# A change to a kernel

A Trainium2 kernel in Tile for eight cores. Each change is traced through the code before it is run; then its result is given, and at the end why.

## The inputs

From the reference program:

~~~python
D_MODEL = 2048
BATCH = 1
SEQ = 256
DEPTH = 2
CHUNK = 64
N_MEM = 256
N_BRANCH = 4
BRANCH_WIDTH = D_MODEL // 4
HEAD_DIM = 128
N_HEADS = BRANCH_WIDTH // HEAD_DIM
IDX_HEADS = 8
IDX_DIM = 64
TOPK_MAX = 256
Q_BLOCK = 128
ROPE_BASE = 10000.0
EPS = 1e-6
W = BRANCH_WIDTH
SPLIT_SIZES = (W, W, W, W, IDX_HEADS * IDX_DIM, IDX_DIM, IDX_HEADS,
               W, W, W, W,
               W, W, W, W,
               W, W,
               N_BRANCH * D_MODEL)
IN_WIDTH = sum(SPLIT_SIZES)
kernel_name = 'hybrid_dsa_retnet_hgrn2_gated_block'
_drawn_inputs = setup_float32
def setup_float32(seed: int = 0) -> dict:
    key = jax.random.key(0)
    ks = jax.random.split(key, 12)
    x = jax.random.normal(ks[0], (BATCH, SEQ, D_MODEL), jnp.float32)
    mem = jax.random.normal(ks[1], (BATCH, N_MEM, D_MODEL), jnp.float32)
    norm_g = 1.0 + 0.02 * jax.random.normal(ks[2], (DEPTH, D_MODEL), jnp.float32)
    w_in = jax.random.normal(ks[3], (DEPTH, D_MODEL, IN_WIDTH), jnp.float32) * D_MODEL ** -0.5
    qk_norm_g = 1.0 + 0.02 * jax.random.normal(ks[4], (DEPTH, 4, HEAD_DIM), jnp.float32)
    ret_norm_g = 1.0 + 0.02 * jax.random.normal(ks[5], (DEPTH, N_HEADS, HEAD_DIM), jnp.float32)
    hgrn_norm_g = 1.0 + 0.02 * jax.random.normal(ks[6], (DEPTH, N_HEADS, HEAD_DIM), jnp.float32)
    lb_logits = 0.5 * jax.random.normal(ks[7], (DEPTH, N_HEADS, HEAD_DIM), jnp.float32)
    w_mem_kv = jax.random.normal(ks[8], (DEPTH, D_MODEL, 2 * W), jnp.float32) * D_MODEL ** -0.5
    w_branch = jax.random.normal(ks[9], (DEPTH, N_BRANCH, W, D_MODEL), jnp.float32) * W ** -0.5
    w_out = jax.random.normal(ks[10], (DEPTH, D_MODEL, D_MODEL), jnp.float32) * D_MODEL ** -0.5
    return {'x': x, 'mem': mem, 'norm_g': norm_g, 'w_in': w_in, 'qk_norm_g': qk_norm_g,
            'ret_norm_g': ret_norm_g, 'hgrn_norm_g': hgrn_norm_g, 'lb_logits': lb_logits,
            'w_mem_kv': w_mem_kv, 'w_branch': w_branch, 'w_out': w_out}
def setup_float32(seed=0):
    import zlib
    import numpy as np
    out = dict(_drawn_inputs(seed))
    spreads = {}
    factors = {'qk_norm_g': 8.0, 'ret_norm_g': 5.241, 'hgrn_norm_g': 5.611}
    for name, (base, spread) in spreads.items():
        noise = np.random.default_rng([zlib.crc32(name.encode()), seed]).standard_normal(out[name].shape)
        drawn = base * np.exp(spread * noise) if base else spread * noise
        out[name] = jnp.asarray(drawn.astype(out[name].dtype))
    for name, factor in factors.items():
        out[name] = (out[name] * factor).astype(out[name].dtype)
    return out
def setup_inputs():
    return {k: jnp.asarray(v).astype(jnp.bfloat16) for k, v in setup_float32(0).items()}
~~~

## The kernel

This version passes the check below. Parts that the changes do not touch are left out, as marked.

~~~python
import itertools
import numpy as np
import concourse.bass as bass
from concourse import mybir
BF = mybir.dt.bfloat16
F32 = mybir.dt.float32
U16 = mybir.dt.uint16
ALU = mybir.AluOpType
ACT = mybir.ActivationFunctionType
AX = mybir.AxisListType
GRP = [list(range(8))]
EPS = 1e-6
# ... lines 13 to 17 left out
def _consts():
# ... lines 19 to 23 left out
    lg = np.log1p(-np.exp2(-5.0 - np.arange(4)))
    ch = t // 64
    dec = np.exp(lg[:, None, None] * np.abs(t[:, None] - t[None, :])) * (ch[None, :] <= ch[:, None])[None]
# ... lines 27 to 44 left out
    vis = np.zeros((4, 64, 256), np.float32)
    for c in range(4):
        vis[c, :, (c + 1) * 64:] = NEG
    return cs, dpack, masks, cpk, vis
def kernel(tc, ins, outs):
# ... lines 50 to 56 left out
    c_vis = nc.inline_tensor(vis_np.astype(ml_dtypes.bfloat16), name="c_vis")
    c_idb = nc.inline_tensor(np.eye(128).astype(ml_dtypes.bfloat16), name="c_idb")
    x, mem, norm_g, w_in = ins["x"], ins["mem"], ins["norm_g"], ins["w_in"]
    qk_g, ret_g, hgrn_g, lbl = ins["qk_norm_g"], ins["ret_norm_g"], ins["hgrn_norm_g"], ins["lb_logits"]
    w_mkv, w_br, w_out = ins["w_mem_kv"], ins["w_branch"], ins["w_out"]
    out = outs[0]
# ... lines 63 to 69 stand in the diff
        return f"{p}{cnt[0]}"
    def after(ld, ev):
        tc.add_manual_dep(ld.ins, ev.ins.name,
                          mybir.DependencyInfo(mybir.DependencyClass.Sync, mybir.DependencyReason.DATA), reason="load order")
    with tc.sbuf_pool(name="sb", bufs=1) as sb, tc.sbuf_pool(name="wk", bufs=1) as wk, \
            tc.psum_pool(name="ps", bufs=8) as ps, tc.manual_schedule(engines={ET.PE, ET.SP, ET.DVE, ET.Pool, ET.Activation}):
        def T(shape, dt, name=None):
            return sb.tile(shape, dt, name=name or nm("t"))
        cur = [wk]
        def S(shape, dt, tag):
            return cur[0].tile(shape, dt, tag=tag, name=nm("w"))
        def TT(shape, dt, tag):
            return sb.tile(shape, dt, tag=tag, name=nm("z"))
        def bank(dt=F32):
            return ps.tile([128, 512 if dt == F32 else 1024], dt, tag="b", name=nm("p"))
        v, a, pe, g = nc.vector, nc.scalar, nc.tensor, nc.gpsimd
        wu = [T([128, 16, 256], BF, f"wu{j}") for j in range(4)]
        wi_ = T([128, 16, 584], BF, "wix")
# ... lines 88 to 90 left out
        def wl_(l):
            return w_in[l].rearrange("(k p) c -> p k c", p=128)
# ... lines 93 to 96 left out
        def load(dst, src, parts, depth=3):
            first = None
            n_ = 16 // parts
            for i in range(parts):
                d = nc.sync.dma_start(out=dst[:, i * n_:(i + 1) * n_, :], in_=src[:, i * n_:(i + 1) * n_, :])
                first = first or d
                if len(chain) >= depth:
                    after(d, chain[-depth])
                chain.append(d)
            return first
        def load_u(l, s_):
            off = base + 512 * is_c + 512 if s_ else base
            return load(wu[s_], wl_(l)[:, :, bass.ds(off, 256)], 2)
        def load_w(l, n, s_):
# ... lines 111 to 113 left out
            else:
                src, off = wl_(l), BASE[n] + 512 * (1 if n == 2 and s_ == 2 else s_)
            return load(wu[s_], src[:, :, bass.ds(hp * 256 + off, 256)], 2)
# ... lines 117 to 123 stand in the diff
            return load(wb, w_br[l].rearrange("n (h p) c -> p (n h) c", p=128)[:, :, bass.ds(pid * 256, 256)], 2)
        def load_out(l):
            return load(wo, w_out[l].rearrange("(k p) c -> p k c", p=128)[:, :, bass.ds(pid * 256, 256)], 2)
        xt = TT([128, 2, 2048], BF, "sh8")
        for c in range(4):
            nc.sync.dma_start(out=xt[:, :, c * 512:(c + 1) * 512],
                              in_=x[0].rearrange("(t p) d -> p t d", p=128)[:, :, c * 512:(c + 1) * 512])
        idb = T([128, 128], BF, "idb")
        g.dma_start(out=idb[:], in_=c_idb[:, :])
# ... lines 133 to 136 left out
        memt = TT([128, 2, 2048], BF, "oall")
        load_u(0, 0)
        pre = list(chain)
# ... lines 140 to 146 stand in the diff
        mt = cx[:, 0:1024].rearrange("p (a b) -> p a b", a=8)
        idf = T([128, 128], F32, "idf")
        ones_b = T([128, 128], BF, "ones_b")
# ... lines 150 to 154 left out
        cols = T([128, 64], F32, "cols")
        def rsq(out_ap, in_ap, n):
            g.tensor_tensor(out_ap, in_ap, nhalf[:, 0:n], ALU.pow)
# ... lines 158 to 164 stand in the diff
        rcol = T([128, 2], F32, "rcol")
        rc2 = T([128, 2], F32, "rc2")
        rrow = T([128, 256], F32, "rrow")
        xo_t = T([128, 2, 256], BF, "xo_t")
        def consts():
            g.dma_start(out=rows2[0:8, :], in_=ret_g[:, :, :].rearrange("l j p -> (l j) p"))
# ... lines 171 to 197 stand in the diff
        def stats_a(ss):
            v.tensor_scalar(ss, ss, 1.0 / 2048, EPS, ALU.mult, ALU.add)
            rsq(rcol[:], ss, 2)
        dgs = []
        def stats_b():
            dgs.clear()
            for t in range(2):
                dg = S([128, 128], F32, f"dg{t}")
                v.tensor_scalar(dg[:], idf[:], rcol[:, t:t + 1], None, ALU.mult)
                dgs.append(dg)
            v.tensor_tensor(rc2[:], rcol[:], rcol[:], ALU.mult)
        def stats_c():
            pb = bank()
            for t in range(2):
                pe.matmul(pb[:, t * 128:(t + 1) * 128], ones_f[:], dgs[t][:], start=True, stop=True)
            v.tensor_copy(rrow[:], pb[:, 0:256])
        lbc = T([128, 2], F32, "lbc")
        fa = [T([128, 2], F32, f"fa{l}") for l in range(2)]
        fb = [T([128, 2], F32, f"fb{l}") for l in range(2)]
        gqk = T([128, 4], F32, "gqk")
# ... lines 218 to 224 stand in the diff
                v.tensor_scalar(lbc[:], lbc[:], 0.5, 0.5, ALU.mult, ALU.add)
                v.memset(fa[0][:], 0.5)
                v.memset(fb[0][:], 0.5)
                v.tensor_scalar(fb[1][:], lbc[:], -0.5, 0.5, ALU.mult, ALU.add)
                v.tensor_scalar(fa[1][:], lbc[:], 0.5, 0.5, ALU.mult, ALU.add)
            if n in (0, 3):
                for l in range(2):
                    for b in range(2):
                        v.scalar_tensor_tensor(gqk[:, 2 * l + b:2 * l + b + 1], cols[:, 32 + 4 * l + 2 * b:33 + 4 * l + 2 * b],
                                               float(128 ** -0.5), cols[:, 33 + 4 * l + 2 * b:34 + 4 * l + 2 * b], ALU.mult, ALU.mult)
            else:
                for l in range(2):
                    w_ = n - 1
                    v.tensor_scalar(hgc[:, w_ * 4 + l * 2:w_ * 4 + l * 2 + 2],
                                    cols[:, bass.ds(hp * 2 + (40 + 8 * w_ + 4 * l), 2)], 0.5, None, ALU.mult)
        mask = T([64, 8, 256], BF, "mask")
# ... lines 241 to 251 left out
        ssall = T([128, 8, 2], F32, "ssall")
        s1_ = T([128, 2], F32, "s1_")
# ... lines 254 to 260 stand in the diff
            def send_mask(self):
                inc = self.cc.remote_dma_broadcast_einops(mask[:], mk[:], remote_sem=self.s_mk, repeat="R p f -> S p R f")
                self.cc.wait_inc(self.s_mk, inc, acquire=[mask[:]])
            def dummy(self):
                if self.has:
                    if self.l == 0:
                        g.memset(kso[:], 0.0)
# ... lines 268 to 294 stand in the diff
                for j in range(4):
                    for k in range(16):
                        r = pe.matmul(pq[:, j * 128:(j + 1) * 128], wi_[:, k, j * 128:(j + 1) * 128], rhs[k],
                                      start=(k == 0), stop=(k == 15))
                for k in range(16):
                    pe.matmul(pw8[0:8, 0:128], wi_[:, k, 576:584], rhs[k], start=(k == 0), stop=(k == 15))
                stats_c()
                qs = S([128, 4, 64], F32, "qs")
                pqv = pq[:].rearrange("p (j h q) -> p j h q", j=4, h=2)
                ws = S([8, 64], F32, "ws")
                a.copy(ws[:], pw8[0:8, 64:128])
                a.copy(qs[:], pqv[:, :, 1, :])
                v.tensor_tensor(ws[:], ws[:], pw8[0:8, 0:64], ALU.add)
                wd = S([8, 8, 64], F32, "wd")
                v.tensor_tensor(wd[:], bd, ws[:].unsqueeze(1).to_broadcast([8, 8, 64]), ALU.mult)
                v.tensor_tensor(qs[:], qs[:], pqv[:, :, 0, :], ALU.add)
                self.qs, self.wd = qs, wd
            def scores(self):
                qs = self.qs
                pw = bank()
                pe.matmul(pw[:, 0:512], ones_f[0:8, :], self.wd[:].rearrange("p a b -> p (a b)"), start=True, stop=True)
# ... lines 316 to 326 stand in the diff
                                           wib[:, b * 256:(b + 1) * 256].unsqueeze(1).to_broadcast([128, 2, 256]),
                                           ALU.max, ALU.mult)
                sc = S([128, 2, 64], F32, "sc")
                v.tensor_reduce(sc[:], rel[:].rearrange("p s (h q) -> p s q h", h=8), axis=AX.X, op=ALU.add)
                for st in range(2):
                    v.tensor_scalar(sc[:, st, :], sc[:, st, :], rcol[:, st:st + 1], None, ALU.mult)
                self.sc = sc
            def topk(self):
                pt = bank()
# ... lines 336 to 342 stand in the diff
                    v.match_replace(tk[:], m8[:], tk[:], GONE)
                v.tensor_scalar(mk[:], tk[:], -2e38, NEG, ALU.is_gt, ALU.mult)
                self.send_mask()
                self.ld3(g.memset(tick[:], 0.0))
        def units(pb, lhs, l, j, mode):
            for t in range(2):
                for i, k in enumerate(KO[l]):
                    if mode:
                        pe.matmul(pb[:, t * 256:(t + 1) * 256], lhs(k)[:, t * 128:(t + 1) * 128], wu[j][:, k, :],
# ... lines 352 to 354 left out
        def ptok_half(pb, lhs, l, j, t):
            for i, k in enumerate(KO[l]):
                r = pe.matmul(pb[:, t * 256:(t + 1) * 256], lhs(k)[:, t * 128:(t + 1) * 128], wu[j][:, k, :],
                              start=(i == 0), stop=(i == 15))
            return r
        def ptr_half(pb, rhs, l, j, hh):
            for i, k in enumerate(KO[l]):
# ... lines 362 to 367 stand in the diff
            if ld:
                ld(ev)
            ptok_half(pb, lhs, l, j, 1)
            return pb
        def ptr(rhs, l, j, ld=None):
            pb = bank()
            ev = ptr_half(pb, rhs, l, j, 0)
            if ld:
                ld(ev)
            ptr_half(pb, rhs, l, j, 1)
            return pb
# ... lines 379 to 381 left out
        def tokscale(out_t, pb):
            for t in range(2):
                a.activation(out_t[:, t, :], pb[:, t * 256:(t + 1) * 256], ACT.Copy, scale=rcol[:, t:t + 1])
        def headnorm(pb, scaled, mid=None):
            ss = S([128, 4], F32, nm("ss"))
            for t in range(2):
                for hh in range(2):
                    sl = pb[:, t * 256 + hh * 128: t * 256 + hh * 128 + 128]
                    i = 2 * t + hh
                    if scaled:
                        a.activation(S([128, 128], BF, "jk")[:], sl, ACT.Square, scale=rcol[:, t:t + 1], accum_out=ss[:, i:i + 1])
                    else:
                        a.activation(S([128, 128], BF, "jk")[:], sl, ACT.Square, accum_out=ss[:, i:i + 1])
            v.tensor_scalar(ss[:], ss[:], 1.0 / 128, EPS, ALU.mult, ALU.add)
# ... lines 396 to 408 left out
        def silu2(zr, tag="th"):
            th = S([128, 512], F32, tag)
            a.activation(th[:], zr, ACT.Tanh, scale=0.5)
            v.scalar_tensor_tensor(th[:], th[:], 1.0, zr, ALU.add, ALU.mult)
            return th
        def gate_fill(l):
            xk = XH(l)
            for n in range(4):
                for ct in range(2):
                    pb = bank()
                    for k in range(16):
                        pe.matmul(pb[:, 0:256], wg[n][:, k, ct * 128:(ct + 1) * 128], xk(k), start=(k == 0), stop=(k == 15))
# ... lines 421 to 424 left out
                    a.activation(gate[:, ct, n, :], gt[:], ACT.Tanh, scale=0.5)
        def stats1(l):
            if l == 0:
                for t in range(2):
                    a.activation(gate[:].rearrange("p a b c -> p (a b c)"), xt[:, t, :], ACT.Square, accum_out=ssq0[:, t:t + 1])
                stats_a(ssq0[:])
            else:
                v.tensor_reduce(s1_[:], ssall[:].rearrange("p r t -> p t r"), axis=AX.X, op=ALU.add)
                stats_a(s1_[:])
        def attn(l, is_mem, ix, fill, send_y, ld):
            xk = XH(l)
            ml = lambda k: memT[:, k, :]
            gi = 2 * l + (1 if is_mem else 0)
# ... lines 438 to 440 left out
            vs = S([128, 2, 256], BF, "vs")
# ... lines 442 to 445 left out
            def qprep(pq):
                a.activation(sq[:], pq[:], ACT.Square)
# ... lines 448 to 454 stand in the diff
                        v.tensor_scalar(kn[:, t, hh * 128:(hh + 1) * 128], pk[:, t * 256 + hh * 128: t * 256 + hh * 128 + 128],
                                        rk[:, 2 * t + hh:2 * t + hh + 1], None, ALU.mult)
                return kn
            def zfin(pz):
                zr = S([128, 512], F32, "zr")
                rowscale(zr[:].rearrange("p (h t) -> p h t", h=2), pz)
                return silu2(zr[:])
            def ktrans(kn):
                pkT = bank()
                transpose4(pkT, 0, kn, idf[:])
                a.copy(kh[:], pkT[:])
                v.tensor_tensor(kl[:], pkT[:], kh[:], ALU.subtract)
            def qscale():
                pss = bank()
                for t in range(2):
                    for hh in range(2):
                        pe.matmul(pss[:, 2 * t + hh:2 * t + hh + 1], sq[:, hh * 256 + t * 128: hh * 256 + t * 128 + 128],
                                  ones_b[:, 0:1], start=True, stop=True)
                v.tensor_tensor(rqv, pss[:, 0:4].rearrange("p (t h) -> p t h", t=2),
                                rc2[:].unsqueeze(2).to_broadcast([128, 2, 2]), ALU.mult)
# ... lines 475 to 525 stand in the diff
                for t in range(2):
                    o_ = lgt[:, t * 256:(t + 1) * 256]
                    qc = slice(hh * 256 + t * 128, hh * 256 + t * 128 + 128)
                    kc = slice(hh * 256, (hh + 1) * 256)
                    pe.matmul(o_, qh[:, qc], kh[:, kc], start=(t == 0), stop=False)
                    pe.matmul(o_, qh[:, qc], kl[:, kc], start=False, stop=False)
# ... lines 532 to 542 stand in the diff
                lgt = lg[hh]
                nm_ = S([128, 2], F32, f"nmx{hh}")
# ... lines 545 to 548 left out
                for t in range(2):
                    a.activation(p_[:, t, :], lgt[:, t * 256:(t + 1) * 256], ACT.Exp, bias=nm_[:, t:t + 1],
                                 scale=rq[:, 2 * t + hh:2 * t + hh + 1], accum_out=rs[:, t:t + 1])
                ps_.append((p_, rs))
            for hh in range(2):
                p_, rs = ps_[hh]
# ... lines 555 to 561 stand in the diff
                pT = bank(BF)
                for st in range(2):
                    for t in range(2):
                        pe.transpose(pT[:, st * 256 + t * 128: st * 256 + t * 128 + 128],
                                     p_[:, t, st * 128:(st + 1) * 128], idb[:])
                s_ = S([128, 512], BF, ("qh", "ql")[hh])
                a.copy(s_[:], pT[:, 0:512])
                pTs.append(s_)
            for hh in range(2):
                po = bank()
                for st in range(2):
                    pe.matmul(po[:, 0:256], vs[:, st, hh * 128:(hh + 1) * 128], pTs[hh][:, st * 256:(st + 1) * 256],
                              start=(st == 0), stop=(st == 1))
                v.scalar_tensor_tensor(yT[:, hh, :], po[:, 0:256], 0.5, sz[:, hh * 256:(hh + 1) * 256],
                                       ALU.mult, ALU.mult)
            send_y()
        def zprep(pz, tag="th"):
            zr = S([128, 512], F32, "zr")
            tokscale(zr[:].rearrange("p (t c) -> p t c", t=2), pz)
            return silu2(zr[:], tag)
        def lin_tail(l, po, sz, gcol, fill, send_y):
            u = S([128, 512], F32, "zr")
            r = headnorm(po, False, lambda: v.tensor_tensor(u[:], po[:], sz[:], ALU.mult))
# ... lines 585 to 589 left out
            fill(4)
            pt = bank(BF)
            transpose4(pt, 0, yt, idb[:])
            for hh in range(2):
                v.tensor_scalar(yT[:, hh, :], pt[:, hh * 256:(hh + 1) * 256], hgc[:, gcol + hh:gcol + hh + 1], None, ALU.mult)
# ... lines 595 to 603 stand in the diff
                ev = e[:].rearrange("p t (h f d) -> p t h f d", h=2, f=2)
                r = S([128, 2, 256], BF, "rp" + w_)
# ... lines 606 to 612 left out
                v.tensor_tensor(rv[:, :, :, 0, :], m1[:], m2[:], ALU.subtract)
# ... lines 614 to 617 left out
                v.tensor_tensor(rv[:, :, :, 1, :], m3[:], m4[:], ALU.add)
                return r
            qr = rope(pq, "q")
            pk = bank()
            ptok_half(pk, xk, l, 1, 0)
            ix.scores()
            ptok_half(pk, xk, l, 1, 1)
            ix.topk()
            kr = rope(pk, "k")
            pv = ptok(xk, l, 2)
            vs = S([128, 2, 256], BF, "vs")
            tokscale(vs, pv)
            pz = ptok(xk, l, 3)
            sz = zprep(pz, "req")
            fill(2)
            pt = bank(BF)
            transpose4(pt, 0, qr, idb[:])
            transpose4(pt, 512, kr, idb[:])
            qT = S([128, 512], BF, "qT")
            kT = S([128, 512], BF, "kT")
            v.tensor_copy(qT[:], pt[:, 0:512])
            a.copy(kT[:], pt[:, 512:1024])
            fill(4)
            sT = []
            for hh in range(2):
                p_ = bank()
# ... lines 644 to 649 left out
            fill(4)
            po = bank()
            for t in range(2):
                for hh in range(2):
                    o_ = po[:, t * 256 + hh * 128: t * 256 + hh * 128 + 128]
                    pe.matmul(o_, sT[hh][:, t * 128:(t + 1) * 128], vs[:, 0, hh * 128:(hh + 1) * 128], start=True, stop=(t == 0))
                    if t == 1:
                        pe.matmul(o_, sT[hh][:, 256:384], vs[:, 1, hh * 128:(hh + 1) * 128], start=False, stop=True)
# ... lines 658 to 666 stand in the diff
            a.activation(fr[:], fr[:], ACT.Tanh, scale=0.5)
            for hh in range(2):
                v.tensor_scalar(fr[:, hh, :], fr[:, hh, :], fb[l][:, hh:hh + 1], fa[l][:, hh:hh + 1], ALU.mult, ALU.add)
# ... lines 670 to 673 left out
            v.tensor_scalar(C32[:], fr[:], -1.0, 1.0, ALU.mult, ALU.add)
            rowscale(A32[:], pq)
            a.copy(C[:], C32[:])
            a.copy(A[:], A32[:])
# ... lines 678 to 680 left out
            pi = bank()
            pz = bank()
            vs = S([128, 2, 256], BF, "vs")
            ug = itertools.chain(units(pi, xk, l, 2, 1), units(pz, xk, l, 3, 1))
            for lev in range(9):
                if lev == 6:
                    tokscale(vs, pi)
                    sz = zprep(pz)
                if lev == 8:
                    pc = bank()
# ... lines 691 to 693 left out
                    a.copy(xc[:].rearrange("p a b -> p (a b)"), pc[:, 0:256])
                    break
                pb = bank()
# ... lines 697 to 700 left out
                if lev == 0:
                    v.tensor_tensor(A32[:], A32[:], fr[:], ALU.mult)
                    a.copy(A[:], A32[:])
                else:
# ... lines 705 to 709 left out
                    a.copy(va(A)[:, :, 1, :], va(A32)[:, :, 1, :])
                    v.tensor_tensor(va(C32)[:, :, 0, :], va(C32)[:, :, 0, :], Ev[:, :, 1:2].to_broadcast([128, 2 * nb, m]), ALU.mult)
                    a.copy(va(C)[:, :, 0, :], va(C32)[:, :, 0, :])
                    if lev < 7:
                        E2 = S([128, 2, nb], F32, "wd" if lev == 1 else f"hE{lev}")
# ... lines 715 to 719 left out
                for _ in range(3):
                    if next(ug, 0) == 0:
                        fill(1)
            po = bank()
            for t in range(2):
                for hh in range(2):
                    o_ = po[:, t * 256 + hh * 128: t * 256 + hh * 128 + 128]
                    pe.matmul(o_, acc[:, hh, t, :], vs[:, t, hh * 128:(hh + 1) * 128], start=True, stop=(t == 0))
                    if t == 1:
                        pe.matmul(o_, xc[:, hh, :], vs[:, 0, hh * 128:(hh + 1) * 128], start=False, stop=True)
            lin_tail(l, po, sz, 4 + 2 * l, fill, send_y)
        yall = TT([128, 16, 256], BF, "ya")
        mall2 = [None, None]
        def body(l, n, cc, s_ks, s_mk, s_y, y_, xstage):
# ... lines 734 to 736 left out
            with tc.sbuf_pool(name=nm("arm"), bufs=1) as arm:
                cur[0] = arm
                gf = gate_fill(l)
                def fill(m):
                    for _ in range(m):
                        next(gf, None)
                def ld(ev):
                    if l == 1:
                        chain.clear()
                        if n == 3:
                            after(load_u(1, 1), ev)
# ... lines 748 to 754 stand in the diff
                    chain.clear()
                    after(load_gate(l, 0), ev)
# ... lines 757 to 762 left out
                    after(load_br(l), ev)
                    load_out(l)
# ... lines 765 to 772 stand in the diff
                            for t in range(2):
                                d = nc.sync.dma_start(out=memt[:, t, :], in_=memv[:, t, :])
# ... lines 775 to 786 stand in the diff
                    if n == 1:
                        g.dma_start(out=cx[:, 0:512].bitcast(F32), in_=c_cs[:, :])
# ... lines 789 to 796 stand in the diff
                if n == 0:
                    attn(l, False, ix, fill, send_y, ld)
                elif n == 1:
                    retn(l, ix, fill, send_y, ld)
                elif n == 2:
                    hgrn(l, ix, fill, send_y, ld)
                else:
                    attn(l, True, ix, fill, send_y, ld)
                fill(99)
                if l == 0:
                    if n == 3:
                        load_w(1, 3, 2)
                        load_u(1, 0)
                        load_idx(1)
                        load_w(1, 3, 3)
# ... lines 812 to 818 stand in the diff
            pb = bank(BF) if l == 0 else bank()
            for c2 in range(2):
                for t in range(2):
                    if l == 0:
                        pe.transpose(pb[:, c2 * 256 + t * 128: c2 * 256 + (t + 1) * 128], xo_t[:, t, c2 * 128:(c2 + 1) * 128], idb[:])
# ... lines 824 to 827 left out
            for ct in range(2):
                acc = S([128, 2, 256], F32, "macc")
                for n2 in range(2):
                    pb = bank()
# ... lines 832 to 837 left out
                    v.scalar_tensor_tensor(tgt[:].rearrange("p a b -> p (a b)"),
                                           gate[:, ct, 2 * n2:2 * n2 + 2, :].rearrange("p a b -> p (a b)"), 1.0, pb[:],
                                           ALU.add, ALU.mult)
                    if n2:
                        v.tensor_tensor(acc[:], acc[:], tgt[:], ALU.add)
                v.tensor_tensor(mT[ct][:], acc[:, 0, :], acc[:, 1, :], ALU.add)
                inc = cc.remote_dma_broadcast_einops(mall[:, ct, :, :], mT[ct][:], remote_sem=sm[ct], repeat="R p t -> S p R t")
                cc.wait_inc(sm[ct], inc, acquire=[mall[:, ct, :, :]])
        def wout(l):
            mall = mall2[l]
            po = [bank(), bank()]
# ... lines 849 to 855 left out
        with tc.collective(replica_groups=GRP, shared_outs=[ks_all[:], mask[:], yall[:]], sems=3) as cc:
# ... lines 857 to 861 left out
        xh0[1] = TT([128, 8, 256], BF, "xh0")
        xh1[1] = TT([128, 8, 256], BF, "xh1")
        yal1 = TT([128, 16, 256], BF, "oall")
        xlo_in = xo[:, :, 1, :, :].rearrange("p r c q -> p r (c q)")
        with tc.collective(replica_groups=GRP, sems=9,
                           shared_outs=[mall2[0][:], xh0[1][:], xh1[1][:], xlo_in, ssall[:], ks_all[:], mask[:], yal1[:]]) as cc:
            sm = cc.sems
            merge(0, yall, cc, sm)
            def xstage():
                po = wout(0)
                sq = S([128, 2, 256], F32, "zr")
                plv = pl[:].rearrange("p (a b c) w q -> p a b c w q", a=2, b=2)
                for c2 in range(2):
                    v.scalar_tensor_tensor(x1[:, c2, :], po[c2][:, 0:256], 0.5, xres[:, c2, :], ALU.mult, ALU.add)
                    gc = gown[:, c2:c2 + 1]
                    v.tensor_scalar(ph[:, c2, :], x1[:, c2, :], gc, None, ALU.mult)
                    dst = (xh0, xh1)[c2][1]
# ... lines 879 to 881 left out
                pss = bank()
# ... lines 883 to 885 left out
                for c2 in range(2):
                    for a_ in range(2):
                        tk_ = slice(a_ * 128, (a_ + 1) * 128)
                        v.scalar_tensor_tensor(plv[:, a_, 0, :, c2, :], x1[:, c2, tk_].rearrange("p (c q) -> p c q", c=2),
                                               gown[:, c2:c2 + 1], ph[:, c2, tk_].rearrange("p (c q) -> p c q", c=2),
                                               ALU.mult, ALU.subtract)
                for a_ in range(2):
                    a.copy(plv[:, a_, 1, :, :, :], plv[:, a_, 0, :, :, :])
# ... lines 894 to 904 left out
        with tc.collective(replica_groups=GRP, sems=4, shared_outs=[mall2[1][:], oall[:]]) as cc:
# ... lines 906 to 908 left out
            for t in range(2):
                v.scalar_tensor_tensor(ph[:, t, :], po[t][:, 0:256], 0.5, xres[:, t, :], ALU.mult, ALU.add)
# ... lines 911 to 914 left out
~~~

## The check

Each version is built for the chip and then run in the instruction-level simulator with its race detector on. The run must end, and the outputs must be finite and agree with the reference within bounds. A version can fail by a data race, a semaphore race, a deadlock, NaN or inf, wrong values, a read of memory that it has not written, or a refusal by the build. The simulator fills memory that was never written with NaN and refuses most reads of bytes that still belong to an earlier tile. Tile gives a tile its slot at its first write; tiles of one tag take their slots in the order in which the code first writes them, while other ready work may be reordered; a deadlock over slots is found when the kernel is built.

## Change 1, to the kernel above

~~~diff
--- before.py
+++ after.py
@@ -63,7 +63,8 @@
     pid = nc.partition_id()
     br = pid // 2
     hp = pid % 2
-    cj = (pid // 4) * 2 + pid % 2
+    cjs = [pid % 4, (pid // 4) * 2 + pid % 2]
+    HAS = [(0, 1), (1, 3)]
     cnt = [0]
     def nm(p):
         cnt[0] += 1
@@ -117,7 +118,8 @@
         def load_idx(l):
             return load(wi_, wl_(l)[:, :, 2048:2632], 4)
         def load_ki(l):
-            return load(wi_[:, :, 512:576], wl_(l)[:, :, 2560:2624], 2)
+            load(wi_[:, :, 448:512], wl_(l)[:, :, 2560:2624], 1)
+            return load(wi_[:, :, 512:576], wl_(l)[:, :, 2560:2624], 1)
         def load_gate(l, n):
             return load(wg[n], wl_(l)[:, :, bass.ds(pid * 256 + (7752 + 2048 * n), 256)], 2)
         def load_br(l):
@@ -140,7 +142,7 @@
         cpk = T([64, 768], BF, "cpk")
         sel = cpk[:, 0:256].rearrange("p (a b) -> p a b", a=2)
         bd = cpk[0:8, 256:768].rearrange("p (a b) -> p a b", a=8)
-        vis = T([64, 256], BF, "vis")
+        vis = T([64, 2, 256], BF, "vis")
         cx = T([128, 1280], U16, "cx")
         cst = cx[:, 0:512].bitcast(F32).rearrange("p (a b c) -> p a b c", a=2, b=2)
         dt_ = cx[:, 512:1280].bitcast(BF).rearrange("p (a b) -> p a b", a=2)
@@ -158,7 +160,7 @@
         xh0 = [TT([128, 8, 256], BF, "xh0"), None]
         xh1 = [TT([128, 8, 256], BF, "xh1"), None]
         xo = T([128, 8, 2, 2, 64], BF, "xo")
-        own = bass.ds(cj * 64, 64)
+        own = [bass.ds(c * 64, 64) for c in cjs]
         KO = [list(range(16)), [0, 2, 4, 6, 8, 10, 12, 14, 1, 3, 5, 7, 9, 11, 13, 15]]
         def XH(l):
             return lambda k: (xh1 if k % 2 else xh0)[l][:, k // 2, :]
@@ -171,27 +173,36 @@
             g.dma_start(out=rows2[8:16, :], in_=hgrn_g[:, :, :].rearrange("l j p -> (l j) p"))
             g.dma_start(out=rows2[16:24, :], in_=lbl[:, :, :].rearrange("l j p -> (l j) p"))
             g.dma_start(out=cpk[:], in_=c_pk[:, :])
-            g.dma_start(out=vis[:], in_=c_vis[bass.ds(cj, 1), :, :].rearrange("o q s -> (o q) s"))
-        def xprep():
+            for l in range(2):
+                g.dma_start(out=vis[:, l, :], in_=c_vis[bass.ds(cjs[l], 1), :, :].rearrange("o q s -> (o q) s"))
+        def xprep(mm0):
             pb = bank(BF)
             pe.transpose(pb[:, 0:40], rows[:], idb[0:40, 0:40])
             v.tensor_copy(cols[:, 0:40], pb[:, 0:40])
+            look = 10
             for k in range(16):
-                pb = bank(BF)
-                for t in range(2):
-                    pe.transpose(pb[:, t * 128:(t + 1) * 128], xt[:, t, k * 128:(k + 1) * 128], idb[:])
+                if k % 2 == 0:
+                    pb = bank(BF)
+                o_ = (k % 2) * 256
+                for t in range(2):
+                    pe.transpose(pb[:, o_ + t * 128:o_ + (t + 1) * 128], xt[:, t, k * 128:(k + 1) * 128], idb[:])
                 gk = cols[:, k:k + 1]
                 xd = (xh1 if k % 2 else xh0)[0]
                 if k % 3 == 2:
-                    v.tensor_scalar(xd[:, k // 2, :], pb[:, 0:256], gk, None, ALU.mult)
+                    v.tensor_scalar(xd[:, k // 2, :], pb[:, o_:o_ + 256], gk, None, ALU.mult)
                 else:
-                    a.activation(xd[:, k // 2, :], pb[:, 0:256], ACT.Copy, scale=gk)
-                v.scalar_tensor_tensor(xo[:, k // 2, 1, k % 2, :], pb[:, own], gk, xd[:, k // 2, own], ALU.mult, ALU.subtract)
+                    a.activation(xd[:, k // 2, :], pb[:, o_:o_ + 256], ACT.Copy, scale=gk)
+                v.scalar_tensor_tensor(xo[:, k // 2, 1, k % 2, :], pb[:, o_:o_ + 256][:, own[0]], gk, xd[:, k // 2, own[0]],
+                                       ALU.mult, ALU.subtract)
+                if k >= look:
+                    mm0(k - look)
+            for k in range(16 - look, 16):
+                mm0(k)
+        def xprep2():
             pb = bank(BF)
             pe.transpose(pb[:, 0:24], rows2[:], idb[0:24, 0:24])
             v.tensor_copy(cols[:, 40:64], pb[:, 0:24])
             v.tensor_copy(idf[:], idb[:])
-            v.tensor_copy(xo_t[:], xt[:, :, bass.ds(pid * 256, 256)])
         memT = T([128, 16, 256], BF, "memT")
         ssq0 = T([128, 2], F32, "ssq0")
         gate = T([128, 2, 4, 256], BF, "gate")
@@ -218,7 +229,9 @@
         hgc = T([128, 8], F32, "hgc")
         gown = T([128, 2], F32, "gown")
         def smallprep(n):
+            xprep2()
             v.tensor_copy(gown[:], cols[:, bass.ds(pid * 2 + 16, 2)])
+            v.tensor_copy(xo_t[:], xt[:, :, bass.ds(pid * 256, 256)])
             if n == 2:
                 v.tensor_sub(lbc[:], cols[:, bass.ds(hp * 2 + 60, 2)], cols[:, bass.ds(hp * 2 + 56, 2)])
                 a.activation(lbc[:], lbc[:], ACT.Tanh, scale=0.5)
@@ -254,7 +267,7 @@
         class Idx:
             def __init__(self, l, n, cc, s_ks, s_mk, yall, ld2, ld3):
                 self.l, self.n, self.cc, self.s_ks, self.s_mk, self.ld2, self.ld3 = l, n, cc, s_ks, s_mk, ld2, ld3
-                self.has = n % 2 == 1
+                self.has = n in HAS[l]
             def send_ks(self):
                 inc = self.cc.remote_dma_broadcast_einops(ks_all[:], kso[:], remote_sem=self.s_ks, repeat="R p q -> S p R q")
                 self.cc.wait_inc(self.s_ks, inc, acquire=[ks_all[:]])
@@ -268,27 +281,37 @@
                     self.send_ks()
                 elif self.l == 0:
                     g.memset(mk[:], 0.0)
+            def start(self):
+                if self.has:
+                    self.q()
+                else:
+                    self.ki()
             def prep(self):
                 l = self.l
-                v.tensor_copy(xo[:, :, 0, 0, :], xh0[l][:, :, own])
-                v.tensor_copy(xo[:, :, 0, 1, :], xh1[l][:, :, own])
-                stats_b()
+                v.tensor_copy(xo[:, :, 0, 0, :], xh0[l][:, :, own[l]])
+                v.tensor_copy(xo[:, :, 0, 1, :], xh1[l][:, :, own[l]])
                 self.rhs = [xo[:, k // 2, :, k % 2, :] for k in range(16)]
             def ki(self):
                 self.prep()
                 pk = bank()
-                for hf in range(2):
-                    for k in range(16):
-                        r = pe.matmul(pk[64 * hf:64 * hf + 64, 0:128], wi_[:, k, 512:576], self.rhs[k], start=(k == 0), stop=(k == 15))
-                self.last = r
-                stats_c()
+                for k in range(16):
+                    pe.matmul(pk[:, 0:128], wi_[:, k, 448:576], self.rhs[k], start=(k == 0), stop=(k == 15))
+                if self.l:
+                    stats1(1)
+                    stats_b()
                 a.copy(kso[:], pk[:, 64:128])
                 v.tensor_tensor(kso[:], kso[:], pk[:, 0:64], ALU.add)
                 self.send_ks()
                 self.ld2(g.memset(tick[:], 0.0))
                 self.send_mask()
+                if self.l == 0:
+                    stats1(0)
+                    stats_b()
+                stats_c()
             def q(self):
                 self.prep()
+                stats1(self.l)
+                stats_b()
                 rhs = self.rhs
                 pq = bank()
                 pw8 = bank()
@@ -316,11 +339,12 @@
                 wib = S([128, 512], F32, "wib")
                 a.copy(wib[:], pw[:, 0:512])
                 rel = S([128, 2, 512], F32, "zr")
+                kc = [0, 256] if self.l else [256, 384]
                 ksf = ks_all[:].rearrange("p r q -> p (r q)")
                 for b in range(2):
                     psc = bank()
                     for st in range(2):
-                        pe.matmul(psc[:, st * 256:(st + 1) * 256], ksf[64 * b:64 * b + 64, st * 256:st * 256 + 128],
+                        pe.matmul(psc[:, st * 256:(st + 1) * 256], ksf[64 * b:64 * b + 64, kc[st]:kc[st] + 128],
                                   qs[64 * b:64 * b + 64, :, :].rearrange("p j q -> p (j q)"), start=True, stop=True)
                     v.scalar_tensor_tensor(rel[:, :, b * 256:(b + 1) * 256],
                                            psc[:].rearrange("p (s c) -> p s c", s=2), 0.0,
@@ -336,7 +360,7 @@
                 for st in range(2):
                     pe.transpose(pt[0:64, st * 128:(st + 1) * 128], self.sc[:, st, :], idf[:])
                 tk = S([64, 256], F32, "tk")
-                v.tensor_tensor(tk[:], pt[0:64, 0:256], vis[:], ALU.add)
+                v.tensor_tensor(tk[:], pt[0:64, 0:256], vis[:, self.l, :], ALU.add)
                 for i in range(8):
                     m8 = S([64, 8], F32, "m8")
                     v.max(m8[:], tk[:])
@@ -362,6 +386,21 @@
                 r = pe.matmul(pb[:, hh * 256:(hh + 1) * 256], wu[j][:, k, hh * 128:(hh + 1) * 128], rhs(k),
                               start=(i == 0), stop=(i == 15))
             return r
+        def ptr_mm(pb, rhs, k, f, e):
+            return pe.matmul(pb[:, 0:256], wu[0][:, k, 0:128], rhs(k), start=f, stop=e)
+        def ptok_mm(pb, lhs, k, f, e):
+            return pe.matmul(pb[:, 0:256], lhs(k)[:, 0:128], wu[0][:, k, :], start=f, stop=e)
+        def first(l, mm, ld):
+            pb = bank()
+            if l == 0:
+                xprep(lambda k: mm(pb, XH(0), k, k == 0, k == 15))
+                smallprep(nn[0])
+            else:
+                for i, k in enumerate(KO[1]):
+                    r = mm(pb, XH(1), k, i == 0, i == 15)
+                ld(r)
+            return pb
+        nn = [0]
         def ptok(lhs, l, j, ld=None):
             pb = bank()
             ev = ptok_half(pb, lhs, l, j, 0)
@@ -448,7 +487,7 @@
                 a.activation(qh[:], pq[:], ACT.Copy, scale=gqk[:, gi:gi + 1])
                 v.scalar_tensor_tensor(ql[:], pq[:], gqk[:, gi:gi + 1], qh[:], ALU.mult, ALU.subtract)
             def knorm(pk):
-                kn = S([128, 2, 256], F32, "wd")
+                kn = S([128, 2, 256], F32, "zr" if is_mem and l else "wd")
                 rk = headnorm(pk, not is_mem)
                 for t in range(2):
                     for hh in range(2):
@@ -475,51 +514,61 @@
                 v.tensor_scalar(rq[:], rq[:], 1.0 / 128, EPS, ALU.mult, ALU.add)
                 rsq(rq[:], rq[:], 4)
                 v.tensor_tensor(rqv, rqv, rcol[:].unsqueeze(2).to_broadcast([128, 2, 2]), ALU.mult)
-            if is_mem:
-                if l == 1:
-                    pk = ptok(ml, 0, 2)
+            if is_mem and l == 1:
+                pk = ptok(ml, 0, 2)
+            pq = first(l, ptr_mm, ld)
+            ix.start()
+            ptr_half(pq, xk, l, 0, 1)
+            qprep(pq)
+            if not is_mem:
+                pk = bank()
+                ptok_half(pk, xk, l, 1, 0)
+                if ix.has:
+                    ix.scores()
+                ptok_half(pk, xk, l, 1, 1)
+                if ix.has:
+                    fill(2)
+                    ix.topk()
+                    pv = ptok(xk, l, 2)
                     kn = knorm(pk)
-                    ktrans(kn)
-                pq = ptr(xk, l, 0, ld)
-                stats1(l)
-                ix.q()
-                qprep(pq)
-                pz = bank()
-                ptr_half(pz, xk, l, 1, 0)
-                ix.scores()
-                ptr_half(pz, xk, l, 1, 1)
-                if l == 0:
-                    for t in range(2):
-                        for kk in range(2):
-                            pb = bank(BF)
-                            for k in range(8):
-                                pe.transpose(pb[:, k * 128:(k + 1) * 128], memt[:, t, (kk * 8 + k) * 128:(kk * 8 + k + 1) * 128], idb[:])
-                            a.copy(memT[:, kk * 8:kk * 8 + 8, t * 128:(t + 1) * 128], pb[:].rearrange("p (k c) -> p k c", k=8))
-                ix.topk()
-                if l == 0:
-                    pk = ptok(ml, 0, 2)
-                    pv = ptok(ml, 0, 3)
+                else:
                     kn = knorm(pk)
-                    ktrans(kn)
-                else:
-                    pv = ptok(ml, 0, 3)
-                a.copy(vs[:].rearrange("p a b -> p (a b)"), pv[:])
-                qscale()
-                sz = zfin(pz)
-                fill(8)
-            else:
-                pq = ptr(xk, l, 0, ld)
-                stats1(l)
-                ix.ki()
-                qprep(pq)
-                pk = ptok(xk, l, 1)
-                kn = knorm(pk)
-                pv = ptok(xk, l, 2)
+                    pv = ptok(xk, l, 2)
                 qscale()
                 ktrans(kn)
                 tokscale(vs, pv)
                 pz = ptr(xk, l, 3)
                 sz = zfin(pz)
+            elif ix.has:
+                kn = knorm(pk)
+                ktrans(kn)
+                pz = bank()
+                ptr_half(pz, xk, l, 1, 0)
+                ix.scores()
+                ptr_half(pz, xk, l, 1, 1)
+                fill(2)
+                ix.topk()
+                pv = ptok(ml, 0, 3)
+                a.copy(vs[:].rearrange("p a b -> p (a b)"), pv[:])
+                qscale()
+                sz = zfin(pz)
+                fill(10)
+            else:
+                pz = ptr(xk, l, 1)
+                for t in range(2):
+                    for kk in range(2):
+                        pb = bank(BF)
+                        for k in range(8):
+                            pe.transpose(pb[:, k * 128:(k + 1) * 128], memt[:, t, (kk * 8 + k) * 128:(kk * 8 + k + 1) * 128], idb[:])
+                        a.copy(memT[:, kk * 8:kk * 8 + 8, t * 128:(t + 1) * 128], pb[:].rearrange("p (k c) -> p k c", k=8))
+                sz = zfin(pz)
+                qscale()
+                pk = ptok(ml, 0, 2)
+                kn = knorm(pk)
+                pv = ptok(ml, 0, 3)
+                ktrans(kn)
+                a.copy(vs[:].rearrange("p a b -> p (a b)"), pv[:])
+                fill(2)
             lg = []
             for hh in range(2):
                 lgt = bank()
@@ -532,11 +581,11 @@
                     pe.matmul(o_, ql[:, qc], kh[:, kc], start=False, stop=(is_mem and t == 1))
                 lg.append(lgt)
             if not is_mem:
-                fill(10)
+                fill(8 if l else 4)
                 for hh in range(2):
                     for t in range(2):
                         for j in range(2):
-                            pe.matmul(lg[hh][:, t * 256:(t + 1) * 256], sel[:, j, :], mask[:, 4 * t + 2 + j, :], start=False,
+                            pe.matmul(lg[hh][:, t * 256:(t + 1) * 256], sel[:, j, :], mask[:, 4 * t + 2 + j if l else 2 * t + j, :], start=False,
                                       stop=(t == 1 and j == 1))
             ps_ = []
             for hh in range(2):
@@ -555,7 +604,7 @@
                 v.reciprocal(rs[:], rs[:])
                 for t in range(2):
                     v.tensor_scalar(p_[:, t, :], p_[:, t, :], rs[:, t:t + 1], None, ALU.mult)
-            fill(3)
+            fill(8)
             pTs = []
             for hh in range(2):
                 p_ = ps_[hh][0]
@@ -595,9 +644,9 @@
             send_y()
         def retn(l, ix, fill, send_y, ld):
             xk = XH(l)
-            pq = ptok(xk, l, 0, ld)
-            stats1(l)
-            ix.q()
+            pq = first(l, ptok_mm, ld)
+            ix.start()
+            ptok_half(pq, xk, l, 0, 1)
             def rope(pb, w_):
                 e = S([128, 2, 256], F32, "re" + w_)
                 tokscale(e, pb)
@@ -658,9 +707,9 @@
             lin_tail(l, po, sz, 2 * l, fill, send_y)
         def hgrn(l, ix, fill, send_y, ld):
             xk = XH(l)
-            pf = ptr(xk, l, 0, ld)
-            stats1(l)
-            ix.ki()
+            pf = first(l, ptr_mm, ld)
+            ix.start()
+            ptr_half(pf, xk, l, 0, 1)
             pq = ptr(xk, l, 1)
             fr = S([128, 2, 256], F32, "fr")
             rowscale(fr[:], pf)
@@ -748,7 +797,7 @@
                         else:
                             after(load_w(1, n, 2), ev)
                             load_w(1, n, 3)
-                        if n % 2:
+                        if ix.has:
                             for q in range(4):
                                 load_gate(1, q)
                 def ld2(ev):
@@ -765,8 +814,11 @@
                 ix = Idx(l, n, cc, s_ks, s_mk, y_, ld2, ld3)
                 chain[:] = pre if l == 0 else []
                 if l == 0:
-                    if n % 2:
+                    if ix.has:
                         load_idx(0)
+                        load_u(0, 1)
+                    else:
+                        load_ki(0)
                         load_u(0, 1)
                         if n == 3:
                             memv = mem[0].rearrange("(t p) d -> p t d", p=128)
@@ -775,12 +827,9 @@
                                 if len(chain) >= 3:
                                     after(d, chain[-3])
                                 chain.append(d)
-                    else:
-                        load_ki(0)
-                        load_u(0, 1)
                     load_w(0, n, 2)
                     load_w(0, n, 3)
-                    if n % 2:
+                    if ix.has:
                         for q in range(4):
                             load_gate(0, q)
                     consts()
@@ -789,8 +838,7 @@
                         g.dma_start(out=cx[:, 512:1280].bitcast(BF), in_=c_d[bass.ds(hp, 1), :, :].rearrange("o p f -> (o p) f"))
                     if n == 2:
                         g.dma_start(out=cx[:, 0:1024], in_=c_m[:, :])
-                    xprep()
-                    smallprep(n)
+                    nn[0] = n
                 else:
                     xstage()
                 ix.dummy()
@@ -812,7 +860,7 @@
                     else:
                         load_u(1, 0)
                         load_u(1, 1)
-                        (load_idx if n == 1 else load_ki)(1)
+                        (load_idx if n in HAS[1] else load_ki)(1)
                 cur[0] = wk
             return incy[0]
         def merge(l, y_, cc, sm):
~~~

### Trace

1. The diff, in order.
- `cj` becomes `cjs` and `HAS` (layer 0: arms 0,1; layer 1: arms 1,3).
- `load_ki` fills `wi_` columns 448:512 and 512:576.
- `vis` becomes [64,2,256] (+512 B); `own` becomes a list.
- `xprep` puts two transposed blocks in one bank and runs first-half matmuls 10 blocks behind; `xprep2` runs from `smallprep`.
- `Idx`: `start`, one 128-column `ki`, stats moved, `kc` and `vis` by layer.
- New `ptr_mm`, `ptok_mm`, `first`.
- `attn` is reordered, `kn` takes tag "zr" for arm 3 in layer 1, and mask slots go by layer.
- `retn`, `hgrn` and the load lists follow `ix.has`.

2. Roles and chunks. With `br = pid // 2`, layer 0 scorers are pids 0–3 and `pid % 4` gives chunks 0–3. Key makers are pids 4–7, also chunks 0–3. Layer 1 scorers are pids 2,3,6,7, and `(pid // 4) * 2 + pid % 2` gives 0,1,2,3. Key makers 0,1,4,5 give 0,1,2,3. Each chunk has one scorer and one key maker in each layer.

3. Does `kc` pick the right slots? `ksf` has 64 columns per pid. In layer 0, [256,384] plus 128 covers pids 4,5 and then 6,7: chunks 0,1,2,3. In layer 1, [0,256] covers pids 0,1 and then 4,5: chunks 0,1,2,3. Mask slots: layer 0 uses `2 * t + j`, pids 0–3; layer 1 uses `4 * t + 2 + j`, pids 2,3,6,7. Both agree with step 2.

4. Layer 1 low parts arrive in `xlo_in` through `plv`, indexed (a b c) by destination with chunk 2a+c, b being a copy. Destination pid has a = pid//4, c = pid%2, which is `cjs[1]`. `prep` takes the high parts with `own[l]`; layer 0's low part uses `own[0]` in `xprep`. High and low match in both layers.

5. Role switches: is anything sent unwritten? Arm 0, layer 0: `dummy` memsets `kso`, `topk` writes `mk`; in layer 1 it is a key maker, writes `kso` in `ki` and resends the old `mk` to slots 0,1, which layer 1 does not read. Arm 3, layer 0: `g.memset(mk[:], 0.0)`, `ki` writes `kso`; in layer 1 `dummy` sends old `kso` to slots 6,7, unread by `kc`, and `topk` rewrites `mk`. Every core still sends ks once and mask once per layer. The written-bytes question closes with the memsets in `dummy`.

6. Could cores wait on one another in a cycle? A scorer's `scores` needs ks from key makers. In layer 0 `ki` does `prep`, 16 matmuls, two copies and `send_ks`, with no need of a mask. In layer 1 `stats1(1)` precedes the copies and needs `ssall`, which every core's xstage produces earlier. Key makers may wait for masks afterwards, and scorers depend only on ks already sent. No cycle is found.

7. `ki` operands: `wi_[:, k, 448:576]` is 128 stationary columns, two equal copies; output `pk[:, 0:128]` fills 128 partitions, the copies on 0–63 and 64–127 as `ksf[64 * b:...]` needs. Columns 0:64 are high and 64:128 low, summed in `kso`. Weights: arm 0 takes `load_idx(0)` then `load_ki(1)`; arm 1 idx twice; arm 2 ki twice; arm 3 `load_ki(0)` then `load_idx(1)`. Every core has the columns for its role.

8. `xprep` by hand. k=0: `o_`=0, new bank, two transposes, then a read at 0:256. k=1: same bank, `o_`=256, while ACT or DVE may still read the first half. Does that collide? The Trainium skill's PSUM page makes two engines in one bank and quadrant an error whatever the columns. It is one tile, and Tile orders any same-bank pair of two engines within a tensor, so each such access waits. At most 512 bf16 elements are 1 KiB of a 2 KiB bank. Transpose starts are even and word-aligned, so pairs land properly. The DVE reads one PSUM operand, `pb`, and one SBUF operand, `xd`.

9. The delayed matmuls: k=10 calls mm0(0), k=15 calls mm0(5), the tail runs 6..15. Sixteen in order, start at 0 and stop at 15, into their own bank; transposes between them use other banks, so `has_written` bits are not disturbed. `XH(0)` block k was written 10 trips earlier. The accumulator's tile is first written after pair 5's transposes. One long-lived bank plus short ones fits eight slots. `ptr_half(pq, xk, l, 0, 1)` or `ptok_half(..., 1)` then writes 256:512; its start clears the bank's bits after the first half has stopped, leaving the data. Columns match: `ptr_mm` uses weights 0:128, `ptok_mm` tokens 0:128.

10. Order of small values. `first` calls `smallprep`, so `xprep2` writes `cols[:, 40:64]` and `idf` before `start` uses `idf` in `stats_b`. `nn[0] = n` is set before the arm is traced. `xo_t` copies `xt` before `stats1(0)`, the later reader. `stats_c` runs inside `start` in both roles, ahead of every `rowscale`, `tokscale`, `qscale` and fill. `stats1(0)` scribbles on `gate` before any fill writes it. No value is taken before its writer.

11. Tag "wd", one slot: `q` writes `self.wd`, `scores` reads it. Arm 3 in layer 1 calls `knorm` between them; in "wd" that would block. The new line `"zr" if is_mem and l else "wd"` avoids it: order in "zr" is xstage's `sq`, `kn`, then `rel`, and `ktrans(kn)` precedes `scores`. Arm 0 in layer 0 calls `knorm` after `topk`, so "wd" is free. Banks in arm 3: `pk`, `pq`, index `pq`, `pw8`, one for stats, five of eight.

12. `attn` branches: arm 0 scorer in layer 0, key maker in layer 1; arm 3 key maker in layer 0 with the `memt` transposes, scorer in layer 1 with `pk` made before `first`. Each defines `pk`, `kn`, `pv` and `sz` once. `retn` calls `scores` always, and arm 1 is in both `HAS` entries. `ld(r)` passes a matmul, as `after` needs, and `wu[1]` for arm 3 is reloaded before `pz`.

13. Space: arm 0 takes the index tags (qs, ws, wib, sc, tk, m8, larger zr) that arm 3's `attn` already had, in separately opened arm pools; `vis` adds 512 B. The SBUF total cannot be formed. Lines 438–445 and 757–762 are left out: the tags of `kh`, `kl` and the rest of `ld2`.

14. Weighing: no fault follows from the printed lines. The riskiest access is the shared transpose bank, closed by same-bank ordering within one tile; next is `kn`, closed by the "zr" tag. What remains is space and the unseen lines. The forecast is a pass.

Verdict before the run: it passes the check (chance of passing: 80 in 100).

### Result

The version passed the check.

## Why change 1 passed

A near version deadlocked:

~~~text
concourse.bass_interp.DeadlockException: Deadlock detected!
Tile w576_4797 (needed by I-4810, InstTensorScalarPtr from kernel.py::494) is waiting for a slot of tag 'wd' of pool 'arm554' (bufs=1); all of that tag's slots are held by w575_4775.
If the tiles on a line above must be live at the same time, raise bufs= for their tag or give some of them another tag.
Core 0, ins I-4811, InstTensorScalarPtr from kernel.py::494 deadlocked waiting for instruction I-4810, InstTensorScalarPtr from kernel.py::494 to start in instruction I-4811
[cut]
~~~

From that version to this one:

~~~diff
--- before.py
+++ after.py
@@ -488,5 +488,5 @@
                 v.scalar_tensor_tensor(ql[:], pq[:], gqk[:, gi:gi + 1], qh[:], ALU.mult, ALU.subtract)
             def knorm(pk):
-                kn = S([128, 2, 256], F32, "wd")
+                kn = S([128, 2, 256], F32, "zr" if is_mem and l else "wd")
                 rk = headnorm(pk, not is_mem)
                 for t in range(2):
~~~

The riskiest place is tag "wd" in arm 3, layer 1. There `q` writes `wd`. Its reader, the `pe.matmul` in `scores` that takes `self.wd`, comes after `kn = knorm(pk)` and `ktrans(kn)`.

The pool has `bufs=1`, so two tiles of one tag that must be live together need a raised `bufs=` for their tag or different tags; the message states this rule. The passing line takes "zr" when `is_mem and l`. In "zr" the order is xstage's `sq`, then `kn`, then `rel`, and `kn`'s last reader, `ktrans(kn)`, precedes `rel`'s first write in `scores`.

The near version differs only in that line and puts `kn` in "wd". Its message says w576 needs a slot held by w575, and that the blocked instruction is an `InstTensorScalarPtr`. That fits `knorm`'s `v.tensor_scalar`, with w575 being `q`'s `wd`, the last tile `q` takes. The message's line 494, counted from the hunk above, is that `v.tensor_scalar`. `nm` numbers every tile that it names from one counter, and in arm 3, layer 1, `kn` takes the next number after `q`'s `wd`, so the code bears this pairing out.

The cycle, likely: the `wd` matmul sits on TensorE behind `ktrans`'s transposes, which need `kn`, which needs the slot that only that matmul frees. The body of `transpose4` is not printed.

Arm 0 in layer 0 may keep "wd", since `scores` and `topk` precede its `knorm`. The deadlock arises while building, so nothing reaches a chip.

The trace in hindsight. The forecast was right. Step 11 decided it: it foresaw the block in "wd" and closed it by the "zr" order.

False details:
- Step 6: "two copies" in `ki` before `send_ks`; the code has one `a.copy` and one `v.tensor_tensor` add.
- Step 6: "scorers depend only on ks already sent" holds for `scores` and `topk`; arm 0 in layer 0 is a scorer and reads `mask` as well, after its own `topk` has sent its part.
- Step 9: "written 10 trips earlier" holds for `mm0(0)` to `mm0(5)` only; block 15 is written in the last trip, just before the tail.
- Step 9: "after pair 5's transposes"; `mm0(0)` runs in trip k=10, before trip 11's transposes fill that bank's second half.
- Step 13: "438–445" includes a printed line, `vs = S([128, 2, 256], BF, "vs")`.

Steps 4 and 13 rested partly on left-out lines. The pass settles, for the simulator, the doubts on space and hidden tags.

To carry over. When a change moves a tile's first write between the write and the last read of another tile with the same one-slot tag, check in every arm and layer that the earlier tile's last reader does not depend on the later tile or stand behind its users.
